# A change to a kernel

A Trainium2 kernel in Tile. Each change is traced through the code before it is run; then its result is given, and at the end why.

## The inputs

From the reference program:

~~~python
D_MODEL = 1024
BATCH = 1
SEQ = 1024
DEPTH = 2
CHUNK = 64
Q_BLOCK = 128
RMS_EPS = 1e-6
SUBLN_EPS = 1e-5
D_MIX = D_MODEL
D_FF = 4 * D_MODEL
DA_WIDTH = D_MIX // 4
DA_V = 64
DA_HEADS = DA_WIDTH // DA_V
DA_QK = DA_V // 2
MLA_WIDTH = D_MIX // 4
MLA_V = 64
MLA_HEADS = MLA_WIDTH // MLA_V
MLA_NOPE = 64
MLA_ROPE = 32
MLA_Q_LORA = D_MODEL // 4
MLA_KV_LORA = D_MODEL // 8
ROPE_THETA = 10000.0
SSM_WIDTH = D_MIX - DA_WIDTH - MLA_WIDTH
SSM_HEAD_DIM = 64
SSM_HEADS = SSM_WIDTH // SSM_HEAD_DIM
SSM_GROUPS = 2
SSM_STATE = 64
CONV_WIDTH = 4
CONV_CH = SSM_WIDTH + 2 * SSM_GROUPS * SSM_STATE
IN_SIZES = (DA_WIDTH, DA_WIDTH, DA_WIDTH, MLA_Q_LORA, MLA_KV_LORA, MLA_ROPE, SSM_WIDTH, CONV_CH, SSM_HEADS)
D_IN = sum(IN_SIZES)
kernel_name = 'hybrid_chunk_causal_parallel_heads'
~~~

The reference program's inputs, by name, type and shape:

~~~text
x: float32 [1, 1024, 1024]
c: float32 [1, 1024]
positions: int32 [1, 1024]
w_ada: float32 [2, 1024, 6144]
b_ada: float32 [2, 6144]
norm_g: float32 [2, 4, 1024]
w_in: float32 [2, 1024, 2472]
diff_lambda: float32 [2, 4, 32]
diff_subln_g: float32 [2, 64]
mla_q_norm_g: float32 [2, 256]
w_uq: float32 [2, 256, 384]
mla_kv_norm_g: float32 [2, 128]
w_ukv: float32 [2, 128, 512]
conv_w: float32 [2, 4, 768]
conv_b: float32 [2, 768]
dt_bias: float32 [2, 8]
a_log: float32 [2, 8]
d_skip: float32 [2, 8]
ssm_norm_g: float32 [2, 512]
w_out: float32 [2, 1024, 1024]
w_up: float32 [2, 1024, 4096]
w_down: float32 [2, 4096, 1024]
~~~

## The kernel

This version passes the check below. Parts that the changes do not touch are left out, as marked.

~~~python
import math
from contextlib import ExitStack, contextmanager
import numpy as np
import concourse.bass as bass
import concourse.tile as tile
from concourse import mybir
from concourse.masks import make_identity
F32 = mybir.dt.float32
F32R = mybir.dt.float32r
I32 = mybir.dt.int32
AF = mybir.ActivationFunctionType
ALU = mybir.AluOpType
AX = mybir.AxisListType
P = 128
T = 1024
NT = T // P
D = 1024
KD = D // P
DEPTH = 2
FF = 4096
D_IN = 2472
RMS_EPS = 1e-6
SUBLN_EPS = 1e-5
UPFRONT, UPPLUS = 8, 0
LC = 2
GROUPS = [4] + [2] * 12 + [4]
C_Q, C_K, C_V, C_CQ, C_CKV, C_KR, C_Z, C_XBC, C_DT = 0, 256, 512, 768, 1024, 1152, 1184, 1696, 2464
SLOT = 2048
R_WORDS = 9 * SLOT + 2 * 8 * 1024
F_WORDS = 14848
INV_FREQ = [float(v) for v in (
    np.float32(1) / (np.float32(10000) ** (np.arange(0, 32, 2).astype(np.float32) / np.float32(32)))
).astype(np.float32)]
class Arena:
    def __init__(self, t, words):
        self.t, self.words = t, words
        self.free = [(0, words)]
        self.ptr = 0
        self.live = {}
    def _take(self, n, top):
        if top:
            for i in range(len(self.free) - 1, -1, -1):
                a, m = self.free[i]
                if m >= n:
                    self._cut(i, a + m - n, n)
# ... lines 46 to 49 left out
        for i in order:
            a, m = self.free[i]
            lo = max(a, self.ptr) if a + m - max(a, self.ptr) >= n else a
            if m >= n:
                self._cut(i, lo, n)
# ... lines 55 to 57 left out
    def _cut(self, i, lo, n):
        a, m = self.free.pop(i)
        parts = []
        if lo > a:
            parts.append((a, lo - a))
        if a + m > lo + n:
            parts.append((lo + n, a + m - lo - n))
        self.free[i:i] = parts
    def get(self, *shape, top=False):
        n = 1
        for s in shape:
            n *= s
        m = (n + 31) // 32 * 32
        lo = self._take(m, top)
        if lo is None:
            raise MemoryError(f"arena: {n} words of {self.free}, live {sorted(self.live.values())}")
        ap = self.t[:, lo:lo + n]
        if len(shape) == 2:
            ap = ap.rearrange("p (a b) -> p a b", b=shape[1])
        elif len(shape) == 3:
            ap = ap.rearrange("p (a b c) -> p a b c", b=shape[1], c=shape[2])
        elif len(shape) == 4:
            ap = ap.rearrange("p (a b c d) -> p a b c d", b=shape[1], c=shape[2], d=shape[3])
        self.live[id(ap)] = (lo, m, ap)
        return ap
    def put(self, *aps):
        for ap in aps:
            lo, m, _ = self.live.pop(id(ap))
            self.free.append((lo, m))
        self.free.sort()
        out = []
        for a, m in self.free:
            if out and out[-1][0] + out[-1][1] == a:
                out[-1] = (out[-1][0], out[-1][1] + m)
            else:
                out.append((a, m))
        self.free = out
def f32(ap):
    return ap.bitcast(F32)
def bcast(ap, n):
    return ap.unsqueeze(len(ap.shape)).to_broadcast(list(ap.shape) + [n])
class Net:
    def __init__(self, ctx, tc, ins):
# ... lines 101 to 103 left out
        pool = lambda name, bufs, **k: ctx.enter_context(tc.tile_pool(name=name, bufs=bufs, **k))
        self.const = pool("const", 1)
        self.small = pool("small", 4)
        self.psum2 = pool("psum2", 2, space=bass.MemoryType.PSUM)
        self.psum = None
        self.dram = pool("dram", 1, space=bass.MemoryType.DRAM)
        self.R = self.const.tile([P, R_WORDS], F32R, name="split")
        self.turn = {}
        self.F = Arena(self.const.tile([P, F_WORDS], F32, name="arena_f"), F_WORDS)
        self.ident = self.const.tile([P, P], F32, name="ident")
        make_identity(nc, self.ident)
    def bank(self, tag="b"):
        if tag not in self.banks:
            tag = "b"
        return self.psum.tile([P, 512], F32, tag=tag, name=f"bank_{tag}", bufs=self.banks[tag])
    @contextmanager
    def phase(self, **banks):
        with self.tc.tile_pool(name="psum", bufs=1, space=bass.MemoryType.PSUM, reuse_waits="tile") as self.psum:
            self.banks = banks
            yield
        self.psum = None
    def bank2(self):
        return self.psum2.tile([P, 1024], F32, tag="s", name="bank_s")
    def slot(self, i, *shape, off=0):
        n = math.prod(shape)
        ap = self.R[:, i * SLOT + off:i * SLOT + off + n]
        if len(shape) == 2:
            ap = ap.rearrange("p (a b) -> p a b", b=shape[1])
        elif len(shape) == 3:
            ap = ap.rearrange("p (a b c) -> p a b c", b=shape[1], c=shape[2])
        return ap
    def ring(self, name, slots, *shape):
        n = self.turn[name] = (self.turn.get(name, -1) + 1) % len(slots)
        i = slots[n]
        return self.slot(int(i), *shape, off=int((i % 1) * SLOT))
    def sm(self, n, tag, dt=F32):
        return self.small.tile([P, n], dt, tag=f"{tag}_{n}", name=f"{tag}_{n}")
    def rsqrt(self, ssq, n, scale, eps):
        nc = self.nc
        m = self.sm(n, "rs_m")
        nc.vector.tensor_scalar(m, ssq, scale, eps, op0=ALU.mult, op1=ALU.add)
        y = self.sm(n, "rs_y")
        nc.vector.tensor_scalar(y.bitcast(I32), m.bitcast(I32), -0.5, 1597463007.0, op0=ALU.mult, op1=ALU.add)
        nc.vector.tensor_scalar(m, m, -0.5, None, op0=ALU.mult)
        t = self.sm(n, "rs_t")
        for _ in range(3):
            if n == 1:
                nc.vector.scalar_tensor_tensor(t, in0=y, scalar=m, in1=y, op0=ALU.mult, op1=ALU.mult)
            else:
                nc.vector.tensor_mul(t, y, y)
                nc.vector.tensor_mul(t, t, m)
            nc.vector.scalar_tensor_tensor(y, in0=t, scalar=1.5, in1=y, op0=ALU.add, op1=ALU.mult)
        return y
    def rstd(self, ssq, y=None):
        nc = self.nc
        y, m, t = self.sm(1, "rstd_y") if y is None else y, self.sm(1, "rstd_m"), self.sm(1, "rstd_t")
        nc.scalar.activation(y, ssq, AF.Sqrt, bias=self.eps, scale=1.0 / D)
        nc.vector.tensor_scalar(m, ssq, -0.5 / D, -0.5 * RMS_EPS, op0=ALU.mult, op1=ALU.add)
        nc.vector.reciprocal(y, y)
        nc.vector.scalar_tensor_tensor(t, in0=y, scalar=m, in1=y, op0=ALU.mult, op1=ALU.mult)
        nc.vector.scalar_tensor_tensor(y, in0=t, scalar=1.5, in1=y, op0=ALU.add, op1=ALU.mult)
        return y
    def mm3(self, out, wh, wl, xh, xl, start, stop):
        mm = self.nc.tensor.matmul
        mm(out, wh, xh, start=start, stop=False)
        mm(out, wh, xl, start=False, stop=False)
        mm(out, wl, xh, start=False, stop=stop)
    def mlp(self, l, hT, y, bg, finish):
        nc, F = self.nc, self.F
# ... lines 173 to 176 left out
        def load_up(f):
            st = F.get(KD, P)
            nc.sync.dma_start(st, w_up[:, :, f * P:(f + 1) * P])
            i = free.pop(0)
            wu = self.slot(i, 2, KD, P)
            nc.scalar.copy(wu[:, 0], st)
            nc.vector.tensor_sub(wu[:, 1], st, f32(wu[:, 0]))
            F.put(st)
            return i, wu
        def up(wu, r, hf):
            sl = slice(hf * 512, hf * 512 + 512)
            ps = self.bank()
            for k in range(KD):
                self.mm3(ps, wu[:, 0, k], wu[:, 1, k], hh[:, k, sl], hl[:, k, sl], k == 0, k == KD - 1)
            t = F.get(512)
            nc.scalar.activation(t, ps, AF.Relu)
            nc.scalar.activation(r[:, 0, sl], t, AF.Square)
            nc.gpsimd.tensor_mul(t, t, t)
            nc.vector.tensor_sub(r[:, 1, sl], t, f32(r[:, 0, sl]))
            F.put(t)
        def load_down(f):
            st = F.get(D)
            nc.sync.dma_start(st, w_dn[f * P:(f + 1) * P, :])
            i = free.pop(0)
            wd = self.slot(i, 2, D)
            nc.scalar.copy(wd[:, 0], st)
            nc.vector.tensor_sub(wd[:, 1], st, f32(wd[:, 0]))
            F.put(st)
            return i, wd
        f0 = 0
        for g, size in enumerate(GROUPS):
# ... lines 208 to 211 left out
            if g == 0:
                wus = [load_up(f) for f in fs]
                rs = [(i, self.slot(i, 2, T)) for i in (free.pop(0) for _ in fs)]
                for hf in range(2):
                    for (_, wu), (_, r) in zip(wus, rs):
                        up(wu, r, hf)
                free.extend(i for i, _ in wus)
                rw = [(r, load_down(f)) for f, r in zip(fs, rs)]
                next(bg, None)
            else:
                for f in fs:
                    i, wu = load_up(f)
                    r = free.pop(0)
                    r = (r, self.slot(r, 2, T))
                    for hf in range(2):
                        up(wu, r[1], hf)
                    free.append(i)
                    rw.append((r, load_down(f)))
                    next(bg, None)
            for t in range(NT):
                tok = slice(t * P, t * P + P)
# ... lines 233 to 237 left out
                if g == 0:
                    nc.scalar.copy(y[:, t], ps)
                else:
                    nc.vector.tensor_add(y[:, t], y[:, t], ps)
                if last:
# ... lines 243 to 245 left out
    def setup(self):
        nc, C, F = self.nc, self.const, self.F
        self.tri = C.tile([P, P], F32, name="tri")
# ... lines 249 to 251 left out
        self.mask = C.tile([P, P], F32, name="mask")
        nc.vector.tensor_scalar(self.mask, self.tri, -1.0, 1.0e30, op0=ALU.add, op1=ALU.mult)
        m = F.get(192)
        nc.gpsimd.memset(m, 0.0)
        nc.gpsimd.memset(m[0:1, 0:64], -1.0e30)
        nc.gpsimd.memset(m[0:1, 128:192], 1.0)
        self.chunk = C.tile([P, 192], F32R, name="chunk_mask")
        nc.vector.tensor_copy(self.chunk, m)
        F.put(m)
        self.eps = C.tile([P, 1], F32, name="eps")
        nc.gpsimd.memset(self.eps, RMS_EPS)
        self.ones = C.tile([P, P], F32, name="ones")
        nc.gpsimd.memset(self.ones, 1.0)
        c8 = F.get(8)
        nc.sync.dma_start(c8, self.i["c"].rearrange("o (p k) -> (o p) k", k=8))
        e8 = F.get(8)
        nc.scalar.activation(e8, c8, AF.Exp, scale=-1.0)
        nc.vector.tensor_scalar(e8, e8, 1.0, None, op0=ALU.add)
        nc.vector.reciprocal(e8, e8)
        self.cond = C.tile([P, 8], F32, name="cond")
        nc.vector.tensor_mul(self.cond, c8, e8)
        F.put(c8, e8)
        self.cz = [C.tile([P, 2, P], F32, name=f"cz{n}") for n in range(2)]
        for b in self.cz:
            nc.gpsimd.memset(b, 0.0)
        self.binit = [C.tile([P, 256], F32, name=f"binit{n}") for n in range(2)]
        for b in self.binit:
            nc.gpsimd.memset(b, 0.0)
        dt = lambda name, shape, d=F32: self.dram.tile(shape, d, name=name)
        self.d_mod = dt("d_mod", [DEPTH, 6, D])
        self.d_x = [dt(f"d_x{n}", [T, D]) for n in range(2 * DEPTH - 1)]
        self.d_qk = [dt(f"d_qk{l}", [4, 2 * P, 2, T], F32R) for l in range(DEPTH)]
        self.d_xbc = [dt(f"d_xbc{l}", [6, P, T]) for l in range(DEPTH)]
        self.d_acs = [dt(f"d_acs{l}", [64, P]) for l in range(DEPTH)]
        self.d_c = [dt(f"d_c{l}", [T, 416]) for l in range(DEPTH)]
        self.d_cc = [dt(f"d_cc{l}", [T, D]) for l in range(DEPTH)]
    def rope_tables(self):
        nc, F = self.nc, self.F
        pi_ = self.small.tile([8, P], I32, tag="pos_i", name="pos_i", bufs=1)
        nc.sync.dma_start(pi_, self.i["positions"].rearrange("o (t p) -> (o t) p", p=P))
        pf = self.small.tile([8, P], F32, tag="pos_f", name="pos_f", bufs=1)
        nc.vector.tensor_copy(pf, pi_)
        ps = self.bank()
        nc.tensor.transpose(ps[:, 0:8], pf, self.ident[0:8, 0:8])
        pos = F.get(8)
        nc.vector.tensor_copy(pos, ps[:, 0:8])
        inv = F.get(16)
        for n, v in enumerate(INV_FREQ):
            nc.gpsimd.memset(inv[:, n:n + 1], v)
        a, n_ = F.get(8, 16), F.get(8, 16)
        nc.vector.tensor_mul(a, bcast(pos, 16), inv.unsqueeze(1).to_broadcast([P, 8, 16]))
        two_pi = 2.0 * math.pi
        parts, rest = [], two_pi
        for _ in range(3):
            q = 2.0 ** (math.floor(math.log2(rest)) - 7)
            v = math.floor(rest / q) * q
            parts.append(v)
            rest -= v
        parts.append(float(np.float32(rest)))
        magic = 12582912.0
        for mult in (4096.0, 1.0):
            nc.vector.tensor_scalar(n_, a, 1.0 / (two_pi * mult), magic, op0=ALU.mult, op1=ALU.add)
            nc.vector.tensor_scalar(n_, n_, -magic, None, op0=ALU.add)
            for v in parts:
                nc.vector.scalar_tensor_tensor(a, in0=n_, scalar=-v * mult, in1=a, op0=ALU.mult, op1=ALU.add)
        nc.vector.tensor_scalar(a, a, 3.1415925, -3.1415925, op0=ALU.min, op1=ALU.max)
        self.rcos = self.const.tile([P, 8, 2, 16], F32, name="rcos")
        self.rsin = self.const.tile([P, 8, 2, 16], F32, name="rsin")
        nc.scalar.activation(n_, a, AF.Sin, scale=0.5)
        nc.vector.tensor_mul(n_, n_, n_)
        nc.vector.tensor_scalar(self.rcos[:, :, 0, :], n_, -2.0, 1.0, op0=ALU.mult, op1=ALU.add)
        nc.vector.tensor_copy(self.rcos[:, :, 1, :], self.rcos[:, :, 0, :])
        nc.scalar.activation(self.rsin[:, :, 1, :], a, AF.Sin)
        nc.vector.tensor_scalar(self.rsin[:, :, 0, :], self.rsin[:, :, 1, :], -1.0, None, op0=ALU.mult)
        F.put(pos, inv, a, n_)
    def params(self, l):
        nc, I, F = self.nc, self.i, self.F
        p = {}
        rows = F.get(P)
        dma = nc.sync.dma_start
        dma(rows[0:24], I["conv_w"][l].rearrange("w (m c) -> (w m) c", c=P))
        dma(rows[24:30], I["conv_b"][l:l + 1].rearrange("o (m c) -> (o m) c", c=P))
        dma(rows[30:34], I["ssm_norm_g"][l:l + 1].rearrange("o (m c) -> (o m) c", c=P))
        dma(rows[34:36], I["mla_q_norm_g"][l:l + 1].rearrange("o (m c) -> (o m) c", c=P))
        dma(rows[36:37], I["mla_kv_norm_g"][l:l + 1])
        dma(rows[37:38, 0:64], I["diff_subln_g"][l:l + 1])
        dma(rows[37:38, 64:128], I["diff_subln_g"][l:l + 1])
        ps = self.bank()
        nc.tensor.transpose(ps[:, 0:38], rows[0:38], self.ident[0:38, 0:38])
        cols = self.const.tile([P, 38], F32, name=f"cols{l}")
        nc.vector.tensor_copy(cols, ps[:, 0:38])
        F.put(rows)
        lam0 = 0.8 - 0.6 * math.exp(-0.3 * l)
        nc.vector.tensor_scalar(cols[:, 0:30], cols[:, 0:30], 0.5, None, op0=ALU.mult)
        nc.vector.tensor_scalar(cols[:, 34:36], cols[:, 34:36], 96.0 ** -0.5, None, op0=ALU.mult)
        nc.vector.tensor_scalar(cols[:, 37:38], cols[:, 37:38], 1.0 - lam0, None, op0=ALU.mult)
        p["tap"] = lambda w, m: cols[:, w * 6 + m:w * 6 + m + 1]
        p["cb"] = lambda m: cols[:, 24 + m:25 + m]
        p["uq"] = [cols[:, 34:35], cols[:, 35:36]]
        p["ukv"] = cols[:, 36:37]
        p["out"] = [cols[:, 37:38]] * 2 + [None] * 2 + [cols[:, 30 + n:31 + n] for n in range(4)]
        h8 = self.const.tile([P, 24], F32, name=f"h8_{l}")
        for n, k in enumerate(("dt_bias", "a_log", "d_skip")):
            dma(h8[:, n * 8:n * 8 + 8], I[k][l:l + 1].to_broadcast([P, 8]))
        p["dtb"], p["a"], p["dsk"] = h8[:, 0:8], h8[:, 8:16], h8[:, 16:24]
        nc.scalar.activation(p["a"], p["a"], AF.Exp)
        lp = F.get(P)
        dma(lp, I["diff_lambda"][l:l + 1].rearrange("o a b -> o (a b)").to_broadcast([P, P]))
        l4 = lp.rearrange("p (x y d) -> p x y d", x=2, y=2)
        pr = F.get(2, 32)
        nc.vector.tensor_mul(pr, l4[:, :, 0, :], l4[:, :, 1, :])
        s2 = self.sm(2, "lam2")
        nc.vector.tensor_reduce(s2, pr, axis=AX.X, op=ALU.add)
        nc.scalar.activation(s2, s2, AF.Exp)
        nlam = self.const.tile([P, 1], F32, name=f"nlam{l}")
        nc.vector.scalar_tensor_tensor(nlam, in0=s2[:, 1:2], scalar=-lam0, in1=s2[:, 0:1], op0=ALU.add, op1=ALU.subtract)
        F.put(lp, pr)
        p["nlam"] = nlam
        return p
    def mod_chunk(self, l, sec, q, dst=None, W=256, on_pe=False):
        nc, F = self.nc, self.F
        c0 = sec * D + q * W
        w = F.get(8, W)
        nc.sync.dma_start(w, self.i["w_ada"][l].rearrange("(p k) n -> p k n", k=8)[:, :, c0:c0 + W])
        self.nmod = getattr(self, "nmod", -1) + 1
        b = self.binit[self.nmod % 2][:, 0:W]
        nc.sync.dma_start(b[0:1], self.i["b_ada"][l:l + 1, c0:c0 + W])
        acc = F.get(W)
        if on_pe:
            ps = self.bank("b")[:, 0:W]
            for k in range(8):
                nc.tensor.matmul(ps, self.cond[:, k:k + 1].to_broadcast([P, P]), w[:, k], start=k == 0, stop=False)
            nc.tensor.matmul(ps, self.ones, b, start=False, stop=True)
            F.put(w)
            yield
        else:
            for k in range(8):
                nc.vector.scalar_tensor_tensor(acc, in0=w[:, k], scalar=self.cond[:, k:k + 1], in1=b if k == 0 else acc,
                                               op0=ALU.mult, op1=ALU.add)
            F.put(w)
            yield
            ps = self.bank("t")[:, 0:W]
            nc.tensor.matmul(ps, self.ones, acc, start=True, stop=True)
        n = P if dst is not None else 1
        o = (dst if dst is not None else acc)[0:n]
        if sec in (0, 3):
            nc.scalar.copy(o, ps[0:n])
        else:
            g = F.get(W)
            row = {1: 0, 2: 1, 4: 2, 5: 3}[sec]
            src = self.i["norm_g"][l, row:row + 1, q * W:q * W + W]
            nc.sync.dma_start(g[0:n], src.to_broadcast([n, W]))
            if sec in (1, 4):
                nc.vector.scalar_tensor_tensor(o, in0=ps[0:n], scalar=1.0, in1=g[0:n], op0=ALU.add, op1=ALU.mult)
            else:
                nc.vector.tensor_mul(o, ps[0:n], g[0:n])
            F.put(g)
        if dst is None:
            nc.sync.dma_start(self.d_mod[l, sec:sec + 1, q * W:q * W + W], o)
        F.put(acc)
    def mod_stream(self, todo, per, lag=1):
        held = []
        for n, a in enumerate(todo):
            c = self.mod_chunk(*a)
            next(c)
            held.append(c)
            if len(held) > lag:
                next(held.pop(0), None)
            if n % per == per - 1:
                yield
        for c in held:
            next(c, None)
    @staticmethod
    def mod_rows(l, secs, W):
        return [(l, s, q, None, W) for s in secs for q in range(D // W)]
    def mod_load(self, l, sec, top=False):
        t = self.F.get(D, top=top)
        self.nc.sync.dma_start(t, self.d_mod[l, sec:sec + 1].to_broadcast([P, D]))
        return t
    def norm(self, x, a, b, xn):
        nc = self.nc
        ss = self.sm(1, "nss")
        nc.scalar.activation(xn, x, AF.Square, accum_out=ss)
        nc.vector.scalar_tensor_tensor(xn, in0=x, scalar=self.rstd(ss), in1=a, op0=ALU.mult, op1=ALU.mult)
        nc.gpsimd.tensor_add(xn, xn, b)
    def transp8(self, x, hi, lo, t, wide=False):
        nc = self.nc
        sl = slice(t * P, t * P + P)
        if wide:
            ps = self.bank2()
            for k in range(KD):
                nc.tensor.transpose(ps[:, k * P:k * P + P], x[:, k * P:k * P + P], self.ident)
            pv = ps.rearrange("p (k q) -> p k q", q=P)
            nc.scalar.copy(hi[:, :, sl], pv)
            nc.vector.tensor_sub(lo[:, :, sl], pv, f32(hi[:, :, sl]))
            return
        for k0 in (0, 4):
            ps = self.bank("t")
            for k in range(4):
                nc.tensor.transpose(ps[:, k * P:k * P + P], x[:, (k0 + k) * P:(k0 + k) * P + P], self.ident)
            pv = ps.rearrange("p (k q) -> p k q", q=P)
            nc.scalar.copy(hi[:, k0:k0 + 4, sl], pv)
            nc.vector.tensor_sub(lo[:, k0:k0 + 4, sl], pv, f32(hi[:, k0:k0 + 4, sl]))
    def get_hT(self):
        return self.slot(9, KD, T), self.slot(13, KD, T)
    def finish(self, y, src, g, dst, t, x, u, junk):
        nc = self.nc
        tok = slice(t * P, t * P + P)
        nc.sync.dma_start(x, src[tok])
        ss = self.sm(1, "fss")
        nc.scalar.activation(junk, y, AF.Square, accum_out=ss)
        nc.vector.scalar_tensor_tensor(u, in0=y, scalar=self.rstd(ss), in1=g, op0=ALU.mult, op1=ALU.mult)
        nc.gpsimd.tensor_add(x, x, u)
        nc.sync.dma_start(dst[tok], x)
    def load_w(self, w, cols, slot, eng=None):
        nc, F = self.nc, self.F
# ... lines 468 to 480 left out
        return wt
    def feat_major(self, wt, m, hT, hf):
        ps = self.bank()
        mm = slice(m * P, m * P + P)
        sl = slice(hf * 512, hf * 512 + 512)
        for k in range(KD):
            self.mm3(ps, wt[:, 0, k, mm], wt[:, 1, k, mm], hT[0][:, k, sl], hT[1][:, k, sl], k == 0, k == KD - 1)
        return ps
    def tok_major(self, wt, hT, t, n):
        ps = self.bank()[:, 0:n]
        sl = slice(t * P, t * P + P)
        for k in range(KD):
            self.mm3(ps, hT[0][:, k, sl], hT[1][:, k, sl], wt[:, 0, k], wt[:, 1, k], k == 0, k == KD - 1)
        return ps
    def in_proj(self, l, hT, st, bg, late):
        nc, F = self.nc, self.F
        w = self.i["w_in"][l]
        p = st["p"]
        pair = lambda m: [(C_Q + m * P, C_Q + m * P + P), (C_K + m * P, C_K + m * P + P)]
        run = lambda c, n=256: [(c, c + n)]
        chunks = [pair(0), run(C_V), run(C_CQ, 212), [(C_CQ + 212, C_Z), (C_DT, C_DT + 8)]]
        chunks += [run(C_XBC + c * 256) for c in range(3)] + [pair(1)] + [run(C_Z + c * 256) for c in range(2)]
        load = lambda c: self.load_w(w, chunks[c], 6 if c % 2 else 2, nc.gpsimd if c > 1 else nc.vector)
        wts = {0: load(0)}
        def ahead(c):
            if c + 1 < len(chunks):
                wts[c + 1] = load(c + 1)
            return wts.pop(c)
        def qk(m, wt, hf):
            for i in range(2):
                s = 32.0 ** -0.5 if i == 0 else 1.0
                ps = self.feat_major(wt, i, hT, hf)
                e = self.ring("pt", (8, 8.5), 2, 512)
                nc.scalar.activation(e[:, 0], ps, AF.Copy, scale=s)
                nc.vector.scalar_tensor_tensor(e[:, 1], in0=ps, scalar=s, in1=f32(e[:, 0]), op0=ALU.mult, op1=ALU.subtract)
                d = self.d_qk[l][:, m * P:m * P + P, i, hf * 512:hf * 512 + 512]
                d = d.rearrange("(h a) r c -> r h a c" if i == 0 else "(a h) r c -> r h a c", a=2)
                for a in range(2):
                    nc.gpsimd.dma_start(d[:, :, a], e)
                next(bg, None)
                yield 5.1
        wt = ahead(0)
        for hf in range(2):
            next(late, None)
            yield from qk(0, wt, hf)
        for _ in late:
            pass
        wt = ahead(1)
        for t in range(NT):
            ps = self.tok_major(wt, hT, t, 256)
            self.split_v(ps.rearrange("p (h e) -> p h e", e=64), st["vda"], t)
            if t % 2:
                next(bg, None)
                yield 5.1
        yield "attend"
        for c in range(2):
            wt = ahead(2 + c)
            for t in range(NT):
                ps = self.tok_major(wt, hT, t, 212)
                tok = slice(t * P, t * P + P)
                n = 212 - 8 * c
                e, j = F.get(212), F.get(212)
                nc.scalar.copy(e[:, 0:n], ps[:, 0:n])
                n0 = 44 if c else 212
                nc.scalar.activation(j[:, 0:n0], ps[:, 0:n0], AF.Square, accum_out=st["css"][:, c, t:t + 1])
                if c:
                    nc.vector.tensor_copy(st["dtr"][:, t], ps[:, 204:212])
                    nc.scalar.activation(j[:, 44:172], ps[:, 44:172], AF.Square, accum_out=st["css"][:, 2, t:t + 1])
                nc.sync.dma_start(self.d_c[l][tok, c * 212:c * 212 + n], e[:, 0:n])
                F.put(e, j)
                if t % 2:
                    next(bg, None)
                    yield 4.6
        first, scores, second, done = self.ssm(l, st)
        for c in range(3):
            wt = ahead(4 + c)
            for m2 in range(2):
                m = c * 2 + m2
                xr, acc = F.get(T + 4), F.get(T)
                nc.gpsimd.memset(xr[:, 0:4], 0.0)
                for hf in range(2):
                    ps = self.feat_major(wt, m2, hT, hf)
                    nc.scalar.copy(xr[:, 4 + hf * 512:516 + hf * 512], ps)
                    nc.scalar.activation(acc[:, hf * 512:hf * 512 + 512], ps, AF.Identity, bias=p["cb"](m), scale=p["tap"](3, m))
                    next(bg, None)
                    yield 5.1
                for j in range(3):
                    nc.vector.scalar_tensor_tensor(acc, in0=xr[:, 1 + j:1 + j + T], scalar=p["tap"](j, m), in1=acc,
                                                   op0=ALU.mult, op1=ALU.add)
                th = xr[:, 4:4 + T]
                nc.scalar.activation(th, acc, AF.Tanh)
                nc.vector.scalar_tensor_tensor(acc, in0=th, scalar=1.0, in1=acc, op0=ALU.add, op1=ALU.mult)
                nc.sync.dma_start(self.d_xbc[l][m], acc)
                F.put(xr, acc)
        wt = ahead(7)
        for hf in range(2):
            yield from qk(1, wt, hf)
        for _ in bg:
            pass
        yield "pairs"
        wz = [ahead(8), ahead(9)]
        held = first(0)
        yield 2.0
        for t in range(NT):
            ps = self.bank()
            tok = slice(t * P, t * P + P)
            for c in range(2):
                for k in range(KD):
                    self.mm3(ps[:, c * 256:c * 256 + 256], hT[0][:, k, tok], hT[1][:, k, tok], wz[c][:, 0, k], wz[c][:, 1, k],
                             k == 0, k == KD - 1)
            z = F.get(512)
            nc.scalar.activation(z, ps, AF.Tanh, scale=0.5)
            nc.vector.scalar_tensor_tensor(z, in0=z, scalar=1.0, in1=ps, op0=ALU.add, op1=ALU.mult)
            yield 5.1
            held = scores(t, held)
            yield 1.0
            new = first(t + 1) if t + 1 < NT else None
            yield 1.0
            if t + 1 == NT:
                yield "hidden"
            second(t, z, held)
            yield 5.0
            held = new
        done()
    def split_v(self, ps, v, t):
        self.nc.scalar.copy(v[:, :, t, 0:64], ps)
        self.nc.vector.tensor_sub(v[:, :, t, 64:128], ps, f32(v[:, :, t, 0:64]))
    def softmax(self, S, n, p, nm, ls):
        nc = self.nc
        nc.vector.tensor_reduce(nm, S[:, 0:n], axis=AX.X, op=ALU.max, negate=True)
        nc.scalar.activation(p[:, 0:n], S[:, 0:n], AF.Exp, bias=nm, accum_out=ls)
    def p_times_v(self, pa, pb, i, v, rl, out):
        nc, F = self.nc, self.F
        bk = self.bank("a")
        acc = bk[:, 0:256]
        for c in range(i + 1):
            last = c == i
            ps = self.bank("t")
            blocks = [(2 * c, pa), (2 * c, pb), (2 * c + 1, pb)] if last else \
                [(2 * c, pa), (2 * c, pb), (2 * c + 1, pa), (2 * c + 1, pb)]
            for n, (j, pt) in enumerate(blocks):
                nc.tensor.transpose(ps[:, n * P:n * P + P], pt[:, j * P:j * P + P], self.ident)
            w = len(blocks) * P
            e = self.ring("pt", (8, 8.5), 2, 512)
            nc.scalar.copy(e[:, 0, 0:w], ps[:, 0:w])
            nc.vector.tensor_sub(e[:, 1, 0:w], ps[:, 0:w], f32(e[:, 0, 0:w]))
            for jj in range(2):
                half = last and jj == 1
                for hl in range(2):
                    nc.tensor.matmul(acc[:, 128:256] if half else acc, v[:, 2 * c + jj],
                                     e[:, hl, 256:384] if half else e[:, hl, jj * 256:jj * 256 + 256],
                                     start=c == 0 and jj == 0 and hl == 0, stop=last and jj == 1 and hl == 1)
            if not last:
                yield
        o = F.get(256)
        nc.scalar.copy(o, acc)
        po = bk[:, 256:512]
        for t in range(2):
# ... lines 639 to 644 left out
    def da_head(self, l, h, st):
        nc, F = self.nc, self.F
        Q, K = [], []
# ... lines 648 to 654 left out
        rl = self.small.tile([P, 8, 2], F32, tag="da_rl", name="da_rl", bufs=2)
        v = st["vda"][:, h]
        def scores(i, pt):
            for t in (2 * i, 2 * i + 1):
# ... lines 659 to 661 left out
                for mp in range(2):
                    S = self.bank2()
# ... lines 664 to 696 left out
        held = iter(())
# ... lines 698 to 709 left out
    def lora(self, l, st):
        nc, F, I = self.nc, self.F, self.i
# ... lines 712 to 717 left out
        nc.scalar.activation(wukv, wukv, AF.Copy, scale=p["ukv"])
# ... lines 719 to 730 left out
        F.put(tmp, k0)
        def first(t):
            cn = F.get(384)
            nc.sync.dma_start(cn, self.d_c[l][t * P:t * P + P, 0:384])
            nc.vector.tensor_scalar(cn[:, 0:256], cn[:, 0:256], rq[:, t:t + 1], None, op0=ALU.mult)
            nc.vector.tensor_scalar(cn[:, 256:384], cn[:, 256:384], rkv[:, t:t + 1], None, op0=ALU.mult)
            ps = self.bank("t")[:, 0:384]
            for k in range(3):
                nc.tensor.transpose(ps[:, k * P:k * P + P], cn[:, k * P:k * P + P], self.ident)
            F.put(cn)
            cT = F.get(384)
            nc.scalar.copy(cT, ps)
            return cT
        def second(t, cT):
            pq = self.bank()[:, 0:384]
            for k in range(2):
# ... lines 747 to 768 left out
        def third(t, qk):
            tok = slice(t * P, t * P + P)
            for src, dst in zip(qk, (st["QT"][:, :, :, t % 2 * P:t % 2 * P + P], st["KT"][:, :, :, tok])):
                pt = self.bank("t")
                for h in range(4):
                    nc.tensor.transpose(pt[0:96, h * P:h * P + P], src[:, h], self.ident)
                pv = pt[0:96].rearrange("p (h q) -> p h q", q=P)
                nc.scalar.copy(dst[0:96, :, 0], pv)
                nc.vector.tensor_sub(dst[0:96, :, 1], pv, f32(dst[0:96, :, 0]))
                F.put(src)
        return first, second, third, lambda: F.put(kr, wuq, wukv)
    def mla(self, l, st, cc):
        nc, F = self.nc, self.F
        first, second, third, done = self.lora(l, st)
        a, b = {}, {}
        def scores(h, i, pt):
            QT, KT = st["QT"][:, h], st["KT"][:, h]
            ll, rl = self.sm(2, "ml_l"), self.sm(2, "ml_rl")
            for tt in range(2):
                n = P * (2 * i + tt + 1)
                tok = slice(tt * P, tt * P + P)
                S = self.bank2()
# ... lines 791 to 801 left out
        def values(h, i, pt):
            rl = pt.pop()
            yield from self.p_times_v(pt[0], pt[1], i, st["vml"][:, h], rl, cc[i][:, :, 256 + h * 64:320 + h * 64])
            F.put(*pt)
        def ahead(n, i):
            t = 2 * i
            if n == 0:
                a[t] = first(t)
            elif n == 1:
                a[t + 1] = first(t + 1)
                b[t] = second(t, a.pop(t))
            elif n == 2:
                b[t + 1] = second(t + 1, a.pop(t + 1))
        for n in range(3):
            ahead(n, 0)
            yield 2.0
        held, last = iter(()), None
        for i in range(4):
            for t in (2 * i, 2 * i + 1):
                third(t, b.pop(t))
                yield 2.0
                next(held, None)
            cc[i] = F.get(2, D, top=True)
            rows = self.d_cc[l][i * 256:i * 256 + 256].rearrange("(t p) e -> p t e", p=P)
            nc.sync.dma_start(cc[i][:, :, 0:256], rows[:, :, 0:256])
            nc.sync.dma_start(cc[i][:, :, 512:1024], rows[:, :, 512:1024])
            for h in range(4):
                pt = []
                for _ in scores(h, i, pt):
                    yield 2.0 + 2 * i
                    next(held, None)
                for _ in held:
                    yield 1.0
# ... lines 835 to 840 left out
            last = i
        done()
        for _ in held:
            yield 1.0
        yield last
    def ssm(self, l, st):
        nc, F = self.nc, self.F
        p = st["p"]
        v, u, z, s = (F.get(8, 8) for _ in range(4))
        nc.vector.tensor_tensor(v, st["dtr"], p["dtb"].unsqueeze(1).to_broadcast([P, 8, 8]), op=ALU.add)
        nc.vector.scalar_tensor_tensor(u, in0=v, scalar=-1.0, in1=v, op0=ALU.mult, op1=ALU.max)
        nc.scalar.activation(u, u, AF.Exp, scale=-1.0)
        nc.vector.tensor_scalar(z, u, 2.0, None, op0=ALU.add)
        nc.vector.reciprocal(z, z)
        nc.vector.tensor_mul(u, u, z)
        nc.vector.tensor_mul(z, u, u)
        nc.vector.tensor_scalar(s, z, 2.0 / 17, 2.0 / 15, op0=ALU.mult, op1=ALU.add)
        for c in (13, 11, 9, 7, 5, 3, 1):
            nc.vector.tensor_mul(s, s, z)
            nc.vector.tensor_scalar(s, s, 2.0 / c, None, op0=ALU.add)
        nc.vector.tensor_mul(s, s, u)
        dt = v
        nc.vector.scalar_tensor_tensor(dt, in0=v, scalar=0.0, in1=s, op0=ALU.max, op1=ALU.add)
        F.put(z, s)
        dA = u
        nc.vector.scalar_tensor_tensor(dA, in0=dt, scalar=-1.0, in1=p["a"].unsqueeze(1).to_broadcast([P, 8, 8]),
                                       op0=ALU.mult, op1=ALU.mult)
        ps = self.bank()
        dA2 = dA.rearrange("p t h -> p (t h)")
        nc.tensor.matmul(ps[:, 0:64], self.tri, dA2, start=True, stop=True)
        nc.tensor.matmul(ps[:, 64:128], self.ones, dA2, start=True, stop=True)
        nacs, de, ea, dec = (F.get(8, 8) for _ in range(4))
        fl = lambda a: a.rearrange("p t h -> p (t h)")
        nc.vector.tensor_scalar(fl(nacs), ps[:, 0:64], -1.0, None, op0=ALU.mult)
        nc.scalar.activation(fl(ea), ps[:, 0:64], AF.Exp)
        nc.vector.tensor_add(fl(de), ps[:, 64:128], fl(nacs))
        nc.scalar.activation(fl(de), fl(de), AF.Exp)
        nc.scalar.activation(fl(dec), ps[:, 64:128], AF.Exp)
        state = F.get(8, 64, top=True)
        nc.gpsimd.memset(state, 0.0)
        F.put(u)
        pt = self.bank("t")[0:64, 0:P]
        nc.tensor.transpose(pt, fl(nacs), self.ident)
        at = F.get(P)
        nc.vector.tensor_scalar(at[0:64], pt, -1.0, None, op0=ALU.mult)
        nc.sync.dma_start(self.d_acs[l], at[0:64])
        F.put(at)
        def first(t):
            tok = slice(t * P, t * P + P)
            xT, cT = F.get(5, P), self.cz[t % 2]
            L = F.get(8, P)
            rows = self.d_acs[l][t * 8:t * 8 + 8].rearrange("(o h) c -> o (h c)", o=1)
            nc.sync.dma_start(L.rearrange("p h c -> p (h c)"), rows.to_broadcast([P, 8 * P]))
            nc.sync.dma_start(xT, self.d_xbc[l][0:5, :, tok].rearrange("m p c -> p m c"))
            for g in range(2):
                nc.sync.dma_start(cT[g * 64:g * 64 + 64, g], self.d_xbc[l][5, g * 64:g * 64 + 64, tok])
            nc.gpsimd.tensor_add(L, L, self.mask.unsqueeze(1).to_broadcast([P, 8, P]))
            for h in range(8):
                nc.scalar.activation(L[:, h], L[:, h], AF.Exp, bias=nacs[:, t, h:h + 1])
            xd, y, xs = F.get(8, 64), F.get(8, 64), F.get(8, 64)
            ps = self.bank("t")
            for k in range(4):
                nc.tensor.transpose(ps[:, k * P:k * P + P], xT[:, k], self.ident)
            nc.scalar.copy(xs.rearrange("p h e -> p (h e)"), ps)
            nc.gpsimd.tensor_mul(xd, xs, bcast(dt[:, t], 64))
            nc.gpsimd.tensor_mul(y, xs, bcast(p["dsk"], 64))
            F.put(xs)
            return xT, xd, y, L
        def scores(t, tiles):
            xT, xd, y, L = tiles
            bt = F.get(P)
            G = self.bank()
            nc.tensor.matmul(G[:, 0:256], xT[:, 4], self.cz[t % 2], start=True, stop=True)
            nc.tensor.transpose(G[:, 256:384], xT[:, 4], self.ident)
            L4 = L.rearrange("p (g h) c -> p g h c", g=2)
            nc.vector.tensor_mul(L4, L4, G[:, 0:256].rearrange("p (g c) -> p g c", g=2).unsqueeze(2).to_broadcast([P, 2, 4, P]))
            nc.scalar.copy(bt, G[:, 256:384])
            F.put(xT)
            return bt, xd, y, L
        def second(t, zt, tiles):
            bt, xd, y, L = tiles
            tok = slice(t * P, t * P + P)
            yd = self.bank()
            for h in range(8):
                nc.tensor.matmul(yd[:, h * 64:h * 64 + 64], L[:, h], xd[:, h], start=True, stop=True)
            nc.vector.tensor_add(y, y, yd.rearrange("p (h e) -> p h e", e=64))
            if t < NT - 1:
                nc.gpsimd.tensor_mul(xd, xd, bcast(de[:, t], 64))
            if t > 0:
                xs = F.get(8, 64)
                yo = self.bank()
                for g in range(2):
                    nc.tensor.matmul(yo[:, g * 256:g * 256 + 256], self.cz[t % 2][:, g],
                                     state[:, g * 4:g * 4 + 4].rearrange("p h e -> p (h e)"), start=True, stop=True)
                nc.vector.tensor_mul(xs, yo.rearrange("p (h e) -> p h e", e=64), bcast(ea[:, t], 64))
                nc.gpsimd.tensor_add(y, y, xs)
                F.put(xs)
            if t < NT - 1:
                if t > 0:
                    nc.gpsimd.tensor_mul(state, state, bcast(dec[:, t], 64))
                sp = self.bank()
                nc.tensor.matmul(sp, bt, xd.rearrange("p h e -> p (h e)"), start=True, stop=True)
                nc.vector.tensor_add(state, state, sp.rearrange("p (h e) -> p h e", e=64))
            yf = y.rearrange("p h e -> p (h e)")
            nc.vector.scalar_tensor_tensor(yf, in0=yf, scalar=0.5, in1=zt, op0=ALU.mult, op1=ALU.mult)
            for g in range(2):
                nc.scalar.activation(zt[:, 0:256], yf[:, g * 256:g * 256 + 256], AF.Square, accum_out=st["yss"][:, t, g:g + 1])
            nc.sync.dma_start(self.d_cc[l][tok, 512:1024], yf)
            F.put(zt, *tiles)
        return first, scores, second, lambda: F.put(v, nacs, de, ea, dec, state)
    def load_wout(self, l, st, n):
        nc, F = self.nc, self.F
        for k in range(len(st["wo"]), len(st["wo"]) + n):
            s = F.get(D)
            nc.sync.dma_start(s, self.i["w_out"][l, k * P:k * P + P])
            wt = self.slot(k, 2, D)
            gn = st["p"]["out"][k]
            if gn is None:
                nc.scalar.copy(wt[:, 0], s)
                nc.vector.tensor_sub(wt[:, 1], s, f32(wt[:, 0]))
            else:
                nc.scalar.activation(wt[:, 0], s, AF.Copy, scale=gn)
                nc.vector.scalar_tensor_tensor(wt[:, 1], in0=s, scalar=gn, in1=f32(wt[:, 0]), op0=ALU.mult, op1=ALU.subtract)
            F.put(s)
            st["wo"].append(wt)
    def out_proj(self, l, t, st, cc, src, dst, g, cT):
        nc, F = self.nc, self.F
# ... lines 968 to 975 left out
        u = F.get(D)
        ss = self.sm(2, "fss")
        for dh in range(2):
            dd = slice(dh * 512, dh * 512 + 512)
            y = self.bank()
            for k in range(KD):
                self.mm3(y, cT[0][:, k], cT[1][:, k], wo[k][:, 0, dd], wo[k][:, 1, dd], k == 0, k == KD - 1)
                if k % 2:
                    yield 1.3
            nc.scalar.activation(u[:, dd], y, AF.Square, accum_out=ss[:, dh:dh + 1])
            nc.scalar.copy(u[:, dd], y)
        x = F.get(D)
        nc.sync.dma_start(x, src[t * P:t * P + P])
        s = self.sm(1, "fs1")
        nc.vector.tensor_add(s, ss[:, 0:1], ss[:, 1:2])
        rs = self.rsqrt(s, 1, 1.0 / D, RMS_EPS)
# ... lines 992 to 995 left out
    def renorm(self, t, src, nxt, hT):
        F = self.F
        x, u = F.get(D), F.get(D)
        self.nc.sync.dma_start(x, src[t * P:t * P + P])
        self.norm(x, *nxt, u)
        F.put(x)
        yield 1.0
        self.transp8(u, hT[0], hT[1], t, True)
        F.put(u)
        yield 1.0
    def mixer(self, l, hT, st, bg, late, src, dst):
        nc, F = self.nc, self.F
        ip = self.in_proj(l, hT, st, bg, late)
        da = self.attention([self.da_head(l, h, st) for h in range(4)])
        self.drain(self.until(ip, "attend"))
        next(da)
        self.weave((80, self.until(da, 2)), (125, self.until(ip, "pairs")))
        self.weave((80, da), (90, self.until(ip, "hidden")))
# ... lines 1014 to 1032 left out
    def until(gen, mark):
        for c in gen:
            if c is mark or (type(c) is int and c == mark):
                return
            yield c
    @staticmethod
    def drain(gen):
        for _ in gen:
            pass
    @staticmethod
    def weave(*streams):
        todo = [[0.0, n, g] for n, g in streams]
        while todo:
            todo.sort(key=lambda s: s[0])
            s = todo[0]
            try:
                c = next(s[2])
                s[0] += c / s[1] if type(c) is float else 0.0
            except StopIteration:
                todo.remove(s)
    @staticmethod
    def chain(*gens):
        for g in gens:
            yield from g
    def run(self, out, dump=None):
        nc, F, I = self.nc, self.F, self.i
# ... lines 1059 to 1094 left out
            def finish(t, slot):
                if t == 0:
                    tail["g"] = self.mod_load(l, 5)
                    tail["x"] = [F.get(D) for _ in range(3)]
                    tail["nxt"] = (self.mod_load(l + 1, 1), self.mod_load(l + 1, 0)) if l + 1 < DEPTH else None
                if tail["nxt"] and t > 0:
                    self.norm(tail["x"][(t - 1) % 3], *tail["nxt"], y[:, t - 1])
                if t < NT:
                    self.finish(y[:, t], self.d_x[2 * l], tail["g"], o, t, tail["x"][t % 3], y[:, t],
                                self.slot(slot, D, off=D * (t % 2)))
# ... lines 1105 to 1113 left out
                def late_norm(y=y):
                    for t in range(NT):
                        self.transp8(y[:, t], hT[0], hT[1], t, True)
                        if t % 4 == 3:
                            yield
                    F.put(y)
# ... lines 1120 to 1123 left out
_INS = ["x", "c", "positions", "w_ada", "b_ada", "norm_g", "w_in", "diff_lambda", "diff_subln_g", "mla_q_norm_g", "w_uq",
        "mla_kv_norm_g", "w_ukv", "conv_w", "conv_b", "dt_bias", "a_log", "d_skip", "ssm_norm_g", "w_out", "w_up", "w_down"]
def build(tc, ins, out):
    with ExitStack() as ctx:
        Net(ctx, tc, ins).run(out)
def kernel(**inputs):
# ... lines 1130 to 1133 left out
    for name in _INS:
        a = np.ascontiguousarray(inputs[name])
        arrays[f"in_{name}"] = a
        aps[name] = nc.dram_tensor(f"in_{name}", a.shape, mybir.dt.from_np(a.dtype), kind="ExternalInput").ap()
    out = nc.dram_tensor("out_x", (1, T, D), F32, kind="ExternalOutput").ap()
# ... lines 1139 to 1143 left out
~~~

## The check

Each version is built for the chip and then run in the instruction-level simulator with its race detector on. The run must end, and the outputs must be finite and agree with the reference within bounds. A version can fail by a data race, a semaphore race, a deadlock, NaN or inf, wrong values, a read of memory that it has not written, or a refusal by the build. The simulator fills memory that was never written with NaN and refuses most reads of bytes that still belong to an earlier tile. Tile gives a tile its slot at its first write; tiles of one tag take their slots in the order in which the code first writes them, while other ready work may be reordered; a deadlock over slots is found when the kernel is built. The race detector takes semaphore waits and drains, with what follows from them, as order. Queue order serves between TensorE's matmuls and transposes, except in the row-tile case below; on another engine it does not order a compute instruction's write after an earlier compute instruction's read, whatever the distance. It also counts as data races, when nothing orders them, two engines on one PSUM bank and 32-partition quadrant, reads included; two matmuls from different row tiles of one tiling mode into one bank and quadrant; and two Pool instructions in which different Q7 cores both read or both write the same 16 partitions, the cores being counted from each operand's start partition. A wait on an engine's compute instruction covers its earlier compute instructions. Most reads of SBUF or PSUM bytes last written under another tensor's name are refused, padding included.

## Change 1, to the kernel above

~~~diff
--- before.py
+++ after.py
@@ -27,7 +27,7 @@
 C_Q, C_K, C_V, C_CQ, C_CKV, C_KR, C_Z, C_XBC, C_DT = 0, 256, 512, 768, 1024, 1152, 1184, 1696, 2464
 SLOT = 2048
 R_WORDS = 9 * SLOT + 2 * 8 * 1024
-F_WORDS = 14848
+F_WORDS = 15744
 INV_FREQ = [float(v) for v in (
     np.float32(1) / (np.float32(10000) ** (np.arange(0, 32, 2).astype(np.float32) / np.float32(32)))
 ).astype(np.float32)]
@@ -140,12 +140,10 @@
         return self.small.tile([P, n], dt, tag=f"{tag}_{n}", name=f"{tag}_{n}")
     def rsqrt(self, ssq, n, scale, eps):
         nc = self.nc
-        m = self.sm(n, "rs_m")
+        m, y, t = (self.small.tile([P, 16], F32, tag=f"rs_{c}", name=f"rs_{c}", bufs=3)[:, 0:n] for c in "myt")
         nc.vector.tensor_scalar(m, ssq, scale, eps, op0=ALU.mult, op1=ALU.add)
-        y = self.sm(n, "rs_y")
         nc.vector.tensor_scalar(y.bitcast(I32), m.bitcast(I32), -0.5, 1597463007.0, op0=ALU.mult, op1=ALU.add)
         nc.vector.tensor_scalar(m, m, -0.5, None, op0=ALU.mult)
-        t = self.sm(n, "rs_t")
         for _ in range(3):
             if n == 1:
                 nc.vector.scalar_tensor_tensor(t, in0=y, scalar=m, in1=y, op0=ALU.mult, op1=ALU.mult)
@@ -274,9 +272,6 @@
         self.cz = [C.tile([P, 2, P], F32, name=f"cz{n}") for n in range(2)]
         for b in self.cz:
             nc.gpsimd.memset(b, 0.0)
-        self.binit = [C.tile([P, 256], F32, name=f"binit{n}") for n in range(2)]
-        for b in self.binit:
-            nc.gpsimd.memset(b, 0.0)
         dt = lambda name, shape, d=F32: self.dram.tile(shape, d, name=name)
         self.d_mod = dt("d_mod", [DEPTH, 6, D])
         self.d_x = [dt(f"d_x{n}", [T, D]) for n in range(2 * DEPTH - 1)]
@@ -287,12 +282,12 @@
         self.d_cc = [dt(f"d_cc{l}", [T, D]) for l in range(DEPTH)]
     def rope_tables(self):
         nc, F = self.nc, self.F
-        pi_ = self.small.tile([8, P], I32, tag="pos_i", name="pos_i", bufs=1)
+        pf, pi = F.get(P), F.get(P)
+        pi_ = pi[0:8].bitcast(I32)
         nc.sync.dma_start(pi_, self.i["positions"].rearrange("o (t p) -> (o t) p", p=P))
-        pf = self.small.tile([8, P], F32, tag="pos_f", name="pos_f", bufs=1)
-        nc.vector.tensor_copy(pf, pi_)
+        nc.vector.tensor_copy(pf[0:8], pi_)
         ps = self.bank()
-        nc.tensor.transpose(ps[:, 0:8], pf, self.ident[0:8, 0:8])
+        nc.tensor.transpose(ps[:, 0:8], pf[0:8], self.ident[0:8, 0:8])
         pos = F.get(8)
         nc.vector.tensor_copy(pos, ps[:, 0:8])
         inv = F.get(16)
@@ -323,7 +318,7 @@
         nc.vector.tensor_copy(self.rcos[:, :, 1, :], self.rcos[:, :, 0, :])
         nc.scalar.activation(self.rsin[:, :, 1, :], a, AF.Sin)
         nc.vector.tensor_scalar(self.rsin[:, :, 0, :], self.rsin[:, :, 1, :], -1.0, None, op0=ALU.mult)
-        F.put(pos, inv, a, n_)
+        F.put(pos, inv, a, n_, pf, pi)
     def params(self, l):
         nc, I, F = self.nc, self.i, self.F
         p = {}
@@ -373,8 +368,8 @@
         c0 = sec * D + q * W
         w = F.get(8, W)
         nc.sync.dma_start(w, self.i["w_ada"][l].rearrange("(p k) n -> p k n", k=8)[:, :, c0:c0 + W])
-        self.nmod = getattr(self, "nmod", -1) + 1
-        b = self.binit[self.nmod % 2][:, 0:W]
+        b = F.get(W)
+        nc.gpsimd.memset(b, 0.0)
         nc.sync.dma_start(b[0:1], self.i["b_ada"][l:l + 1, c0:c0 + W])
         acc = F.get(W)
         if on_pe:
@@ -382,13 +377,13 @@
             for k in range(8):
                 nc.tensor.matmul(ps, self.cond[:, k:k + 1].to_broadcast([P, P]), w[:, k], start=k == 0, stop=False)
             nc.tensor.matmul(ps, self.ones, b, start=False, stop=True)
-            F.put(w)
+            F.put(w, b)
             yield
         else:
             for k in range(8):
                 nc.vector.scalar_tensor_tensor(acc, in0=w[:, k], scalar=self.cond[:, k:k + 1], in1=b if k == 0 else acc,
                                                op0=ALU.mult, op1=ALU.add)
-            F.put(w)
+            F.put(w, b)
             yield
             ps = self.bank("t")[:, 0:W]
             nc.tensor.matmul(ps, self.ones, acc, start=True, stop=True)
@@ -551,27 +546,37 @@
                 if t % 2:
                     next(bg, None)
                     yield 4.6
-        first, scores, second, done = self.ssm(l, st)
+        ssm = self.ssm(l, st)
+        next(ssm)
         for c in range(3):
             wt = ahead(4 + c)
             for m2 in range(2):
                 m = c * 2 + m2
-                xr, acc = F.get(T + 4), F.get(T)
-                nc.gpsimd.memset(xr[:, 0:4], 0.0)
+                prev = None
                 for hf in range(2):
                     ps = self.feat_major(wt, m2, hT, hf)
-                    nc.scalar.copy(xr[:, 4 + hf * 512:516 + hf * 512], ps)
-                    nc.scalar.activation(acc[:, hf * 512:hf * 512 + 512], ps, AF.Identity, bias=p["cb"](m), scale=p["tap"](3, m))
+                    xr, acc = F.get(516), F.get(512)
+                    nc.scalar.copy(xr[:, 4:516], ps)
+                    if hf == 0:
+                        nc.gpsimd.memset(xr[:, 0:4], 0.0)
+                    else:
+                        nc.gpsimd.tensor_copy(xr[:, 0:4], prev[:, 512:516])
+                        F.put(prev)
+                    nc.scalar.activation(acc, ps, AF.Identity, bias=p["cb"](m), scale=p["tap"](3, m))
                     next(bg, None)
                     yield 5.1
-                for j in range(3):
-                    nc.vector.scalar_tensor_tensor(acc, in0=xr[:, 1 + j:1 + j + T], scalar=p["tap"](j, m), in1=acc,
-                                                   op0=ALU.mult, op1=ALU.add)
-                th = xr[:, 4:4 + T]
-                nc.scalar.activation(th, acc, AF.Tanh)
-                nc.vector.scalar_tensor_tensor(acc, in0=th, scalar=1.0, in1=acc, op0=ALU.add, op1=ALU.mult)
-                nc.sync.dma_start(self.d_xbc[l][m], acc)
-                F.put(xr, acc)
+                    for j in range(3):
+                        nc.vector.scalar_tensor_tensor(acc, in0=xr[:, 1 + j:513 + j], scalar=p["tap"](j, m), in1=acc,
+                                                       op0=ALU.mult, op1=ALU.add)
+                    th = F.get(512)
+                    nc.scalar.activation(th, acc, AF.Tanh)
+                    nc.vector.scalar_tensor_tensor(acc, in0=th, scalar=1.0, in1=acc, op0=ALU.add, op1=ALU.mult)
+                    nc.sync.dma_start(self.d_xbc[l][m, :, hf * 512:hf * 512 + 512], acc)
+                    F.put(th, acc)
+                    prev = xr
+                F.put(prev)
+            if c == 0:
+                first, scores, second, done = next(ssm)
         wt = ahead(7)
         for hf in range(2):
             yield from qk(1, wt, hf)
@@ -865,7 +870,8 @@
         dA = u
         nc.vector.scalar_tensor_tensor(dA, in0=dt, scalar=-1.0, in1=p["a"].unsqueeze(1).to_broadcast([P, 8, 8]),
                                        op0=ALU.mult, op1=ALU.mult)
-        ps = self.bank()
+        yield
+        ps = self.bank("t")
         dA2 = dA.rearrange("p t h -> p (t h)")
         nc.tensor.matmul(ps[:, 0:64], self.tri, dA2, start=True, stop=True)
         nc.tensor.matmul(ps[:, 64:128], self.ones, dA2, start=True, stop=True)
@@ -947,7 +953,7 @@
                 nc.scalar.activation(zt[:, 0:256], yf[:, g * 256:g * 256 + 256], AF.Square, accum_out=st["yss"][:, t, g:g + 1])
             nc.sync.dma_start(self.d_cc[l][tok, 512:1024], yf)
             F.put(zt, *tiles)
-        return first, scores, second, lambda: F.put(v, nacs, de, ea, dec, state)
+        yield first, scores, second, lambda: F.put(v, nacs, de, ea, dec, state)
     def load_wout(self, l, st, n):
         nc, F = self.nc, self.F
         for k in range(len(st["wo"]), len(st["wo"]) + n):
~~~

### Trace

1. The diff in order.
   - `F_WORDS` goes from 14848 to 15744: the fp32 arena grows by 896 words.
   - `rsqrt`: the tiles `rs_m`, `rs_y`, `rs_t` become [P,16] with tags not keyed by n, `bufs=3`, sliced to n.
   - `setup`: the two `binit` tiles go.
   - `rope_tables`: `pos_i` and `pos_f` move from the small pool into the arena (`pf`, `pi`).
   - `mod_chunk`: `b` comes from the arena, is zeroed by Pool each time, and is put with `w`.
   - `in_proj`: `ssm` is driven as a generator; the conv runs per 512-token half with a carried `prev` and a separate `th`.
   - `ssm`: a bare `yield` is added, `ps` moves from bank "b" to bank "t", and `return` becomes `yield`.

2. SBUF space. `R_WORDS` = 18432 + 16384 = 34816 words = 139264 B. The arena is 62976 B. Together they take 202240 B of the about 208 KiB that the Trainium skill gives as usable per partition, leaving about 10,600 B. Printed constants: ident, tri, mask, ones 2048; chunk 768; eps and cond 64; cz 2048; rcos and rsin 2048; cols 320; h8 192; nlam 64; sum 7552. Printed small tags come to about 1856 B (rs 3×3×64 = 576; rstd 384; lam2, nss, two fss, fs1, ml_l, ml_rl at 128 each; da_rl 128). About 1,200 B remain for hidden tiles, so the full total cannot be formed. The change itself adds 3584 B and removes 2048 (`binit`) and 1024 (`pos_*`), net +512. The rs tags cost 12 slots of at least 32 B per distinct n before, 576 B now. With n of 1 and any two further sizes the old cost was at least 1152 B, which covers the 512. It is plausible that it fits, though the sizes used in hidden lines are not shown.

3. `rsqrt` operands. Does a slice of [P,16] read unwritten columns? Every instruction writes and reads `[:, 0:n]` only: `m` is written first, then `y` from `m`, then `t`. The bitcasts are on slices, as `f32(wu[:, 0])` already does. The returned shape is still [P,n]. The printed call has n = 1; a hidden call with n above 16 would break, but nothing printed needs one. The `yss` tile has 8×2 = 16 columns, which agrees with 16.

4. Slots of the `rs_y` tag. Old tags were separate per n with four slots; now all sizes share three. Can a result held for long starve later calls? `lora` uses `rq[:, t:t + 1]` and `rkv[:, t:t + 1]` in `first(t)` for t = 0 to 7, so if these are `rsqrt` results they occupy up to two slots through most of `mla`. `out_proj` then calls `self.rsqrt(s, 1, ...)`, whose `y` is used in the same block and dies at once. Two held plus one turning is three, which is enough when a free slot is handed out. `m` and `t` die within the call. A third long-lived result, for example from `yss`, would exhaust the tag and stop the build in a deadlock. Where `rq`, `rkv` and the `yss` scale are made is left out, so this stays open as a risk, not a finding.

5. `rope_tables`. `pi[0:8].bitcast(I32)` receives an int32 DMA of [8,128]; `pf[0:8]` is written by the Vector copy, then transposed with `ident[0:8, 0:8]` into `ps[:, 0:8]`. Only partitions 0 to 7 are read and all are written. Both lie under the arena's own name. `F.put(..., pf, pi)` passes the original objects, whose ids are in `live`; `pi` does not shadow `math.pi`. Closed.

6. `mod_chunk`. Who writes `b` before it is read? `nc.gpsimd.memset(b, 0.0)` covers all W columns on 128 partitions, then the DMA overwrites `b[0:1]`. Both writes, and the readers (the k = 0 Vector step, or the matmul with `self.ones`), go through Tile's access tracking on the arena tile, so memset, DMA and reader are ordered. `F.put(w, b)` follows the last use in both branches, and a later taker writes after it in program order, which Tile orders. After the put, `b` is not named again. Live words per chunk rise by W, at most 256, for the time `w` lives; the arena grew by 896, and `mod_stream` with its lag holds only `acc` across the yield in the Vector branch. Enough, as far as the visible users go.

7. Conv, first half. `xr` [516], `acc` [512]. The scalar copy fills 4..515, the memset fills 0..3. For j = 0, `xr[:, 1:513]`, so element n is token n−3; for j = 2, `xr[:, 3:515]`, token n−1; tap 3 is applied to token n by the activation. This matches the old `1 + j` indexing. `th` is separate, so `xr` keeps raw tokens; `prev = xr`.

8. Conv, second half. `tensor_copy(xr[:, 0:4], prev[:, 512:516])` takes positions 512..515, which are tokens 508..511, since position 4+n is token n. Element 0 with j = 0 reads position 1 = token 509 = 512−3. Right. Had `th` still overlaid `xr`, these would be tanh values; it does not. `F.put(prev)` comes after the copy is written, and the old half's Vector reads precede it too. At the end `F.put(prev)` frees the second `xr`. All gets have matching puts: per half `th`, `acc`, and `xr` through `prev`.

9. Conv output. `d_xbc[l][m, :, hf*512:...]` is [P,512] from `acc`; two halves cover 1024. `first(t)` reads after `yield "pairs"`, through a Tile DRAM tile, so ordered. Peak arena use per m: 544 + 544 + 512 while `prev` lives, then 544 + 512 + 512; formerly 1056 + 1024 = 2080. Smaller. The Pool copy and memset are SBUF only, legal for Pool, and both start at partition 0, so core ownership is the same.

10. `ssm` as a generator. `next(ssm)` runs to the bare `yield`, leaving `v` and `u` taken and `z`, `s` put. At c = 0, `next(ssm)` resumes and yields the tuple; it happens once, before `held = first(0)`. The nested functions contain no yield. Intermediate values do not leak into `in_proj`'s own yields. `done` keeps its closures.

11. Bank "t". `ps` takes "t" and later `pt = self.bank("t")` is requested. Could a single slot lock? The last reader of `ps` is the Exp into `dec`, written before the transpose into `pt`, so `ps` releases without needing `pt`. Users such as `p_times_v` fill and drain "t" without yielding in between. Each matmul there has `start=True` and nothing stays open across the second group.

12. Weighing. Every visible new access is written first and indexed correctly. The riskiest new access is the carried `prev[:, 512:516]`, closed by the separate `th = F.get(512)`. What remains is the shared three-slot `rs_y` tag (a build deadlock) and hidden space sums. The forecast is that it passes, with the deadlock as the main alternative.

Verdict before the run: it passes the check (chance of passing: 70 in 100).

### Result

The version deadlocked.

~~~text
DeadlockException: Deadlock detected!
Tile rs_y_4928 (needed by I-4931, InstTensorScalarPtr from kernel.py::145) is waiting for a slot of tag 'rs_y' (without tag= or offset=, a tile's tag is its name) of pool 'small' (bufs=3); all of that tag's slots are held by rs_y_4310, rs_y_4325, rs_y_4671.
Tile bank_a_5019 (needed by I-5027, InstMatmult from kernel.py::635) is waiting for a slot of tag 'a' of pool 'psum' (bufs=1); all of that tag's slots are held by bank_a_4955.
Tile bank_s_5169 (needed by I-5170, InstMatmult from kernel.py::166) is waiting for a slot of tag 's' of pool 'psum2' (bufs=2); all of that tag's slots are held by bank_s_5070, bank_s_5148.
If the tiles on a line above must be live at the same time, raise bufs= for their tag or give some of them another tag.
  line 1145, in kernel: with tile.TileContext(nc) as tc:
~~~

## Trying a fix

Step 4 named this fault. `rs_y_4928`, needed by I-4931 at line 145, the first write of `y`, waits behind `rs_y_4310`, `rs_y_4325` and `rs_y_4671`: three held results fill `bufs=3`. The waits on `bank_a_5019` and `bank_s_5169` are likely consequences. Results need slots per size again; scratch does not.

~~~diff
--- before.py
+++ after.py
@@ -141,5 +141,6 @@
     def rsqrt(self, ssq, n, scale, eps):
         nc = self.nc
-        m, y, t = (self.small.tile([P, 16], F32, tag=f"rs_{c}", name=f"rs_{c}", bufs=3)[:, 0:n] for c in "myt")
+        m, t = (self.small.tile([P, 16], F32, tag=f"rs_{c}", name=f"rs_{c}", bufs=2)[:, 0:n] for c in "mt")
+        y = self.sm(n, "rs_y")
         nc.vector.tensor_scalar(m, ssq, scale, eps, op0=ALU.mult, op1=ALU.add)
         nc.vector.tensor_scalar(y.bitcast(I32), m.bitcast(I32), -0.5, 1597463007.0, op0=ALU.mult, op1=ALU.add)
~~~

`y` regains the tags and four slots per size that passed before the change. `m` and `t` die inside their call, so two shared slots cannot lock. The rs tags now cost 256 B plus four padded slots per size; with three sizes the whole change needs no more SBUF than the passing kernel, but hidden sizes leave that total open. The remaining risk is another fault behind the deadlock, such as the moved bank "t". Chance of passing: 84 in 100.

The patched version passed the check.

The run confirms that separate `rs_y` tags per size with the pool's four slots, and `m` and `t` on two shared slots each, build without deadlock and agree with the reference; nothing was run on a chip. The patch cures the fault for the check and gives up the sharing of `y`. The run does not show that results need a tag per size: one shared `rs_y` tag with more than three slots was not tried. That the bank waits were consequences was a guess, which the run bears out.

## Why change 1 failed

A tag's live tiles may not exceed its `bufs`; the rule comes from the message. `return y` hands the tile out, so its slot frees only after the caller's last reader, while `m` and `t` die inside the call. Before the change `self.sm(n, "rs_y")` protected these lines: each n had its own tag with the small pool's four slots, so results of one size could not block another's. The message gives neither the sizes of the three holders nor the calls that made them, and most callers of `rsqrt` are in left-out lines.

On a chip. The build stops while the instructions are being ordered, so no program exists and nothing reaches a chip.

The trace in hindsight. Step 4 had the right question and left it open. It took `rq[:, t:t + 1]` and `rkv[:, t:t + 1]` as possibly held through `mla`, counted "two held plus one turning is three", and said that a result in `out_proj` "dies at once", though the lines after that call are left out. It noted that a third long-lived result, for example from `yss`, would deadlock the build, but did not count one.

The printed code argued against that margin. The code keeps `st["yss"]`, sums of squares per token and group, so another normalisation scale is likely formed from them; how long it lives is not printed. `mixer` weaves the generators `da` and `ip`, and `mla` yields costs in the same way, so a value written early can outlive many later calls. The change gave `m`, `y` and `t` alike one tag of three slots each for all sizes, although `y` is returned. Step 12 named this deadlock as the main alternative, yet the verdict gave passing 70.

Step 2 added its list of small tags wrongly: the parts it names make 1984 B, not 1856 B, so about 1,050 B and not about 1,200 B remain for hidden tiles. This did not decide the result; the patched version was built, so its own total fits.

To carry over. When a change merges pool tags or lowers their `bufs`, split the tiles into those that die in the helper and those it returns. At each new tile's first write, count the returned tiles that later code still reads, woven generators included, and the new one against `bufs`.
